# A change to a kernel

A Trainium2 kernel in raw Bass. Each change is traced through the code before it is run; then its result is given, and at the end why.

## The inputs

From the reference program:

~~~python
D_MODEL = 1024
BATCH = 1
SEQ = 256
DEPTH = 2
MEM_LEN = 256
EPS = 1e-6
CONV_A_WIDTH = D_MODEL // 2
CONV_A_KERNEL = 31
DIL_PATTERNS = ((128, 1), (512, 4), (2048, 16))
DIL_GROUPS = len(DIL_PATTERNS)
DIL_HEADS = 4
DIL_HEAD_DIM = 64
DIL_WIDTH = DIL_GROUPS * DIL_HEADS * DIL_HEAD_DIM
DIL_OUT = DIL_HEADS * DIL_HEAD_DIM
BLOCK = 128
SC_WIDTH = D_MODEL // 2
SC_KERNEL = 3
N_BRANCH = 3
OFF_A = 0
OFF_Q = OFF_A + 2 * CONV_A_WIDTH
OFF_K = OFF_Q + DIL_WIDTH
OFF_V = OFF_K + DIL_WIDTH
OFF_CB = OFF_V + DIL_WIDTH
OFF_CC = OFF_CB + SC_WIDTH
OFF_CH = OFF_CC + SC_WIDTH
OFF_G = OFF_CH + SC_WIDTH
N_IN = OFF_G + N_BRANCH * D_MODEL
XATTN_HEADS = 4
XATTN_HEAD_DIM = D_MODEL // XATTN_HEADS
D_FF = ((8 * D_MODEL // 3 + 255) // 256) * 256
N_EXPERTS = 8
TOP_K = 2
MOE_FF = 7 * D_MODEL // 2
N_DENSE = (DEPTH + 1) // 2
N_MOE = DEPTH // 2
kernel_name = "hybrid_conv_dilated_shortconv_moe_block"
_drawn_inputs = setup_inputs
def setup_inputs(seed: int = 0) -> dict:
    key = jax.random.key(seed)
    ks = iter(jax.random.split(key, 40))
    def nrm(shape, scale):
        return jax.random.normal(next(ks), shape, jnp.float32) * scale
    def gain(shape):
        return 1.0 + nrm(shape, 0.02)
    L = DEPTH
    return {
        "x": nrm((BATCH, SEQ, D_MODEL), 1.0),
        "mem": nrm((BATCH, MEM_LEN, D_MODEL), 1.0),
        "norm_mix_g": gain((L, D_MODEL)),
        "w_in": nrm((L, D_MODEL, N_IN), D_MODEL ** -0.5),
        "b_in": nrm((L, N_IN), 0.02),
        "a_conv_w": nrm((L, CONV_A_KERNEL, CONV_A_WIDTH), CONV_A_KERNEL ** -0.5),
        "a_conv_b": nrm((L, CONV_A_WIDTH), 0.02),
        "a_ln_g": gain((L, CONV_A_WIDTH)),
        "a_ln_b": nrm((L, CONV_A_WIDTH), 0.02),
        "a_w_out": nrm((L, CONV_A_WIDTH, D_MODEL), CONV_A_WIDTH ** -0.5),
        "b_w_out": nrm((L, DIL_OUT, D_MODEL), DIL_OUT ** -0.5),
        "c_conv_w": nrm((L, SC_KERNEL, SC_WIDTH), SC_KERNEL ** -0.5),
        "c_w_out": nrm((L, SC_WIDTH, D_MODEL), SC_WIDTH ** -0.5),
        "w_o": nrm((L, D_MODEL, D_MODEL), D_MODEL ** -0.5),
        "norm_x_g": gain((L, D_MODEL)),
        "norm_mem_g": gain((L, D_MODEL)),
        "xq_w": nrm((L, D_MODEL, D_MODEL), D_MODEL ** -0.5),
        "xk_w": nrm((L, D_MODEL, D_MODEL), D_MODEL ** -0.5),
        "xv_w": nrm((L, D_MODEL, D_MODEL), D_MODEL ** -0.5),
        "xo_w": nrm((L, D_MODEL, D_MODEL), D_MODEL ** -0.5),
        "norm_ffn_g": gain((L, D_MODEL)),
        "ffn_w1": nrm((N_DENSE, D_MODEL, D_FF), D_MODEL ** -0.5),
        "ffn_w3": nrm((N_DENSE, D_MODEL, D_FF), D_MODEL ** -0.5),
        "ffn_w2": nrm((N_DENSE, D_FF, D_MODEL), D_FF ** -0.5),
        "moe_router": nrm((N_MOE, D_MODEL, N_EXPERTS), D_MODEL ** -0.5),
        "moe_w1": nrm((N_MOE, N_EXPERTS, D_MODEL, MOE_FF), D_MODEL ** -0.5),
        "moe_w3": nrm((N_MOE, N_EXPERTS, D_MODEL, MOE_FF), D_MODEL ** -0.5),
        "moe_w2": nrm((N_MOE, N_EXPERTS, MOE_FF, D_MODEL), MOE_FF ** -0.5),
        "final_g": gain((D_MODEL,)),
    }
def setup_inputs(seed=0):
    import zlib
    import numpy as np
    out = dict(_drawn_inputs(seed))
    spreads = {}
    factors = {'a_ln_b': 2.807,
     'norm_x_g': 5.042,
     'norm_mem_g': 4.225,
     'final_g': 7.495,
     'norm_ffn_g': 3.41}
    for name, (base, spread) in spreads.items():
        noise = np.random.default_rng([zlib.crc32(name.encode()), seed]).standard_normal(out[name].shape)
        drawn = base * np.exp(spread * noise) if base else spread * noise
        out[name] = __import__('jax').numpy.asarray(drawn.astype(out[name].dtype))
    for name, factor in factors.items():
        out[name] = (out[name] * factor).astype(out[name].dtype)
    return out
~~~

## The kernel

This version passes the check below. Parts that the changes do not touch are left out, as marked.

~~~python
import concourse.bass as bass
from concourse import mybir
from contextlib import ExitStack
F32 = mybir.dt.float32
F32R = mybir.dt.float32r
BF16 = mybir.dt.bfloat16
U32 = mybir.dt.uint32
I32 = mybir.dt.int32
ALU = mybir.AluOpType
ACT = mybir.ActivationFunctionType
AX = mybir.AxisListType
P = 128
D = 1024
S = 256
DB = D // P
TB = S // P
EPS = 1e-6
LAYERS = 2
AW = 512
AB = AW // P
KA, KC = 31, 3
GROUPS, HEADS, DH = 3, 4, 64
XH = 4
FF = 2816
FFB = FF // 256
# ... lines 26 to 31 left out
PLAN = [("agate", 0), ("aval", 0), ("agate", 1), ("aval", 1)]
# ... lines 33 to 38 left out
AT = {what: c for c, what in enumerate(PLAN)}
IN_BLOCK = {"aval": 0, "agate": 2, "q": 4, "k": 7, "v": 10, "cb": 13, "cc": 15, "ch": 17, "ga": 19, "gb": 23, "gc": 27}
C_FFN = len(PLAN)
HEAD_AT = [10, 13, 16, 19]
OT_AT = 23
CONV_C_AT = {17: (0, 1), 20: (2, 3)}
# ... lines 45 to 51 stand in the diff
MOE = BASE[1] + 57
PER_E = 6 * FSTEPS
EXTRAS = 3
# ... lines 55 to 60 stand in the diff
        def sb(name, shape, dt=F32):
            return ctx.enter_context(nc.sbuf_tensor(name, shape, dt))
        def sem(name):
            return ctx.enter_context(nc.semaphore(name))
# ... lines 65 to 67 left out
        h_hl = sb("h_hl", [P, 2, DB, S], F32R)
        act_hl = sb("act_hl", [P, 4096], F32R)
# ... lines 70 to 72 left out
        par = sb("par", [P, 4, P])
        ident = sb("ident", [P, P])
        ones = sb("ones", [P, P])
        mask = sb("mask", [P, GROUPS, S], BF16)
# ... lines 77 to 83 stand in the diff
                size *= s_
# ... lines 85 to 96 left out
        sq, hf = u(0, DB, S), u(2048, DB, S)
        qT, kT = u(0, 6, S), u(1536, 6, S)
        vtok = u(3072, TB, GROUPS * HEADS * DH)
        apad = u(4608, AB, KA - 1 + S)
        aacc, agate = u(5752, AB, S), u(5752, AB, S)
        cb = u(6776, AB, S)
        cpad = u(7800, AB, KC - 1 + S)
        cacc, ccv, asq = u(8832, AB, S), u(8832, AB, S), u(8832, AB, S)
        gates = u(6776, DB, S)
# ... lines 106 to 108 left out
        merged = u(12672, DB, S)
# ... lines 110 to 114 left out
        kx, qx = u(4096, DB, S), u(6144, DB, S)
        vx = u(8192, TB, D)
        probx = u(10240, XH * TB, S)
        pTx = u(12288, XH * TB, S)
        m_hi, m_lo = v(0, DB, S), v(2048, DB, S)
        xg_hi, xg_lo = v(0, DB, S), v(2048, DB, S)
        sil, gf = u(4096, 2, 512), u(5120, 2, 512)
# ... lines 122 to 145 left out
        root_t = wts[:, 10:12]
# ... lines 147 to 164 left out
        lo_ready = sem("lo_ready")
        w_used = sem("w_used")
# ... lines 167 to 171 left out
        x_ready = sem("x_ready")
# ... lines 173 to 176 left out
        rt_ready = sem("rt_ready")
# ... lines 178 to 185 stand in the diff
        gated = sem("gated")
        pads = sem("pads")
# ... lines 188 to 200 left out
        silu_s, g_s, g_hi_s, g_lo_s = sem("silu_s"), sem("g_s"), sem("g_hi_s"), sem("g_lo_s")
# ... lines 202 to 218 left out
        dve_own, fo_own = sem("dve_own"), sem("fo_own")
        round_own = sem("round_own")
        block = ctx.enter_context(nc.Block())
        def local(n):
            lay = int(n >= BASE[1])
            return lay, n - BASE[lay]
        def kind(n):
            return PLAN[local(n)[1]][0]
# ... lines 227 to 233 left out
        def x_at(q, pair):
            return (x_ready, 4 * q - 4 + pair + 1) if q else (in_x[pair // 2], 16)
        def used_words(n):
            return 1024 if local(n)[1] < len(PLAN) and kind(n) == "bout" else CW
# ... lines 238 to 247 stand in the diff
                return x_ready, 12 * lay + (0 if kind(n) == "wo" else 4) + PLAN[c][1] + 1
            dense = [BASE[i] + k for i in range(LAYERS) for k in range(C_FFN) if PLAN[k][0] not in ("wo", "xo")]
            mine = by_vector(n)
            return (out_dve if mine else out_act), sum(1 for m in dense if m <= n and by_vector(m) == mine)
# ... lines 252 to 255 left out
        def _(sp):
            def load(at, src, wait=None, words=CW):
                if wait is not None:
                    sp.wait_ge(lo_ready, wait)
                sp.dma_start(raw[:, at, 0:words], src[:, 0:words]).then_inc(w_raw[at], 16)
            def dense(n):
                load(n % RAW, stream[n], n - RAW + 1 if n >= RAW else None, used_words(n))
            sp.dma_start(par[:], columns).then_inc(in_par, 16)
# ... lines 264 to 417 left out
        def _(act):
# ... lines 419 to 437 left out
            def raw_hi(q, pair):
# ... lines 439 to 443 left out
                ins.then_inc(xg_hi_s, 1)
            def norm_hi(q, pairs=range(4)):
                for pair in pairs:
                    act.wait_ge(hf_ready, 4 * q + pair + 1)
                    act.activation(h_hl[:, 0, 2 * pair:2 * pair + 2, :], hf[:, 2 * pair:2 * pair + 2, :],
                                   ACT.Copy).then_inc(h_hi_s, 1)
# ... lines 450 to 452 left out
            for half in range(2):
# ... lines 454 to 457 left out
                act.activation(whi[:, 0, words], raw[:, 0, words], ACT.Copy).then_inc((c0_hi, hi_ready)[half], 1)
# ... lines 459 to 461 left out
            root(0)
# ... lines 463 to 474 stand in the diff
                if k:
                    act.wait_ge(o_ready, k)
                act.activation(prob0, prob0, ACT.Exp, bias=small[:, 0:1], accum_out=small[:, 4:5])
                act.activation(prob1, prob1, ACT.Exp, bias=small[:, 1:2], accum_out=small[:, 5:6])\
                   .then_inc(pr_ready, 1)
            def head_pT(lay, h):
# ... lines 481 to 483 left out
                act.activation(pT1[:, 2, :], bank[6][:, 0:256], ACT.Copy).then_inc(pT_ready, 1)
            def post(n):
                lay, c = local(n)
                b = BASE[lay]
                what, i = PLAN[c]
                act.wait_ge(w_used, n + 1)
                if what in IN_BLOCK:
# ... lines 491 to 515 stand in the diff
                    if lay == 0:
                        raw_hi(2, i)
                    squares(3 * lay + 2, i)
                if c == C_AT:
                    act.wait_ge(c_f, lay + 1)
                    act.activation(c_hi, cacc, ACT.Copy).then_inc(c_hi_s, 1)
# ... lines 522 to 524 left out
                if c == OT_AT:
                    act.wait_ge(oT_done, lay + 1)
                    act.activation(o_hi, bank[4][:].rearrange("p (a b) -> p a b", a=2), ACT.Copy).then_inc(o_hi_s, 1)
                if c == AT["aout", 1]:
                    for half in range(2):
                        act.activation(m_hi[:, 4 * half:4 * half + 4, :], hf[:, 4 * half:4 * half + 4, :],
                                       ACT.Copy).then_inc(m_hi_s, 1)
                if c == AT["ga", 3]:
                    for pair in range(4):
                        act.wait_ge(gated, 8 * lay + 4 + pair + 1)
# ... lines 535 to 552 left out
                if c == AT["xv", 3]:
                    for i in range(4):
                        act.wait_ge(xpv_done, 4 * lay + i + 1)
                        act.activation(h_hl[:, 0, 2 * i:2 * i + 2, :], bank[4 + i][:].rearrange("p (a b) -> p a b", a=2),
                                       ACT.Copy).then_inc(xo_hi_s, 1)
# ... lines 558 to 564 left out
            def after_split(n):
                lay, c = local(n)
                if unscaled(n) and PLAN[c][0] == "agate":
                    i = PLAN[c][1]
                    s_, val = taken(n)
                    act.wait_ge(s_, val)
                    for k in range(2):
                        to = agate[:, 2 * i + k, :]
                        ins = act.activation(to, to, ACT.Sigmoid, bias=bias(lay, 2 * (IN_BLOCK["agate"] + i) + k))
# ... lines 574 to 579 stand in the diff
                        act.activation(msq[:, 2 * k:2 * k + 2, :], memhat[:, 2 * k:2 * k + 2, :],
                                       ACT.Square).then_inc(msq_ready, 1)
                if n == 6:
                    act.wait_ge(mss_done, 1)
                    s_, val = taken(3)
                    act.wait_ge(s_, val)
                    act.activation(rstd[:], bank[7][:, 0:256], ACT.Sqrt, bias=small[:, 32:33]).then_inc(mrt_ready, 1)
# ... lines 587 to 592 left out
                if c == LN_AT[1]:
                    act.wait_ge(ln_st, 2 * lay + 2)
                    act.activation(rstd[:], bank[LN_BANK[1]][:, 0:256], ACT.Sqrt, scale=float(D) / AW,
                                   bias=small[:, 32:33]).then_inc(ln_rt, 1)
                if c == LN_AT[1] + 1:
                    act.wait_ge(ln_y, lay + 1)
                    for k in range(AB):
                        ins = act.activation(asq[:, k, :], aacc[:, k, :], ACT.Silu,
                                             scale=par[:, 3, A_LG + 4 * lay + k:A_LG + 4 * lay + k + 1],
                                             bias=par[:, 3, A_LB + 4 * lay + k:A_LB + 4 * lay + k + 1])
                    ins.then_inc(a_f, 1)
                    act.wait_ge(a_f, lay + 1)
                    act.activation(a_hi, asq, ACT.Copy).then_inc(a_hi_s, 1)
                if c == MEM_AT[0]:
                    for half in range(2):
# ... lines 608 to 620 stand in the diff
                b = BASE[lay]
                for n in range(b + SPLIT, b + C_FFN):
# ... lines 623 to 625 left out
                if lay == 0:
# ... lines 627 to 630 left out
                            split(f + k)
# ... lines 632 to 641 stand in the diff
                    steps(0, True)
# ... lines 643 to 649 stand in the diff
                        raw_hi(3, i)
# ... lines 651 to 655 left out
                else:
                    for n in range(MOE - SPLIT, MOE):
                        post(n)
                        split(n + SPLIT)
            act.wait_ge(ss_done, 6)
            act.activation(root_t, bank[3][:, 0:2], ACT.Sqrt, bias=small[:, 32:33]).then_inc(rt_ready, 1)
            def token_rows():
                act.wait_ge(rl_ready, 1)
                for at, i in enumerate(ROW_ORDER):
                    act.wait_ge(ht_done, at + 1)
                    act.activation(htok[:, i // 2, 512 * (i % 2):512 * (i % 2) + 512], bank[ROW_BANK[i]][:], ACT.Copy,
                                   scale=root_t[:, i // 2:i // 2 + 1]).then_inc(ht_ready, 1)
# ... lines 668 to 675 left out
            def experts(r):
                first = MOE + NE * PER_E * r
                def gathered(count):
                    for k in range(2):
                        act.wait_ge((ga_half, ga_done)[k], count)
                        act.activation(he_hi[:, 512 * k:512 * k + 512], bank[2 + k][:], ACT.Copy).then_inc(he_hi_s, 1)
# ... lines 682 to 780 left out
        def _(dve):
            own = [0]
            def mine(ins):
                own[0] += 1
                ins.then_inc(dve_own, 1)
            def settled():
                dve.wait_ge(dve_own, own[0])
# ... lines 788 to 829 left out
            for half in range(2):
# ... lines 831 to 834 left out
                dve.tensor_tensor(wlo[:, 0, words], raw[:, 0, words], whi[:, 0, words].bitcast(F32), ALU.subtract)\
                   .then_inc((c0_lo, lo_ready)[half], 1)
            split(1)
            reciprocal_root(0)
# ... lines 839 to 846 stand in the diff
                    k, c = divmod(taps[0] - KA * AB * lay, AB)
                    w = par[:, 1 + lay, 4 * k + c:4 * k + c + 1]
                    src = apad[:, c, k:k + S]
# ... lines 850 to 857 left out
            def conv_c_ops(lay, blocks):
                for k in range(KC):
                    for c in blocks:
                        at = C_CW + 12 * lay + 4 * k + c
                        w = par[:, 3, at:at + 1]
                        src = cpad[:, c, k:k + S]
# ... lines 864 to 892 left out
            def gate_out(n, k):
                what, i = PLAN[local(n)[1]]
                to = (merged if what == "cout" else gates)[:, 4 * i + 2 * k:4 * i + 2 * k + 2, :]
                return dve.tensor_tensor(to, bank[2 * (n % 2) + k][:].rearrange("p (a b) -> p a b", a=2), to, ALU.mult)
            def add_out(pair):
                to = merged[:, 2 * pair:2 * pair + 2, :]
                dve.tensor_tensor(to, gates[:, 2 * pair:2 * pair + 2, :], to, ALU.add).then_inc(gated, 1)
            def post(n):
# ... lines 901 to 903 left out
                src = bank[2 * (n % 2)]
                dve.wait_ge(w_used, n + 1)
                if what == "agate" and unscaled(n):
# ... lines 907 to 934 stand in the diff
                                      vbias[:, 256 * i:256 * i + 256].unsqueeze(1).to_broadcast([P, TB, 256]), ALU.add)\
                       .then_inc(out_dve, 1)
                elif what in ("wo", "xo"):
# ... lines 938 to 940 left out
                    if what == "xo" and lay:
                        s_, val = taken(n)
                        dve.wait_ge(s_, val)
                        for k in (2 * i, 2 * i + 1):
                            ins = dve.tensor_scalar(hf[:, k, :], xT[:, k, :], par[:, 3, gain(5) + k:gain(5) + k + 1],
                                                    None, ALU.mult)
                        ins.then_inc(hf_ready, 1)
# ... lines 948 to 955 stand in the diff
                    if what != "cout":
                        s_, val = taken(n)
                        dve.wait_ge(s_, val)
# ... lines 959 to 962 left out
                elif (what, i) == ("ga", 3):
                    s_, val = taken(n)
                    dve.wait_ge(s_, val)
# ... lines 966 to 1052 left out
                if c == AT["xv", 3]:
                    for i in range(4):
                        dve.wait_ge(xo_hi_s, 4 * lay + i + 1)
                        dve.tensor_tensor(h_hl[:, 1, 2 * i:2 * i + 2, :], bank[4 + i][:].rearrange("p (a b) -> p a b", a=2),
                                          h_hl[:, 0, 2 * i:2 * i + 2, :].bitcast(F32), ALU.subtract).then_inc(xo_lo_s, 1)
                if c == AT["xo", 3] and lay == 0:
                    raw_lo(2, 3)
                    split(b + C_FFN + 2)
# ... lines 1061 to 1081 stand in the diff
                lay, c = local(n)
                if unscaled(n) and c < 2:
                    normalise(3 * lay, True, (2 * c, 2 * c + 1))
            for lay in range(LAYERS):
# ... lines 1086 to 1090 left out
                if lay == 0:
# ... lines 1092 to 1097 left out
                            raw_lo(2, 2)
# ... lines 1099 to 1107 stand in the diff
                    steps(0, True)
# ... lines 1109 to 1114 stand in the diff
                        if i < 3:
                            dve.wait_ge(ff_done, i + 1)
                        else:
                            dve.wait_ge(w_used, BASE[1])
                        xb = xT[:, 2 * i:2 * i + 2, :]
                        dve.tensor_tensor(xb, bank[4 + i][:].rearrange("p (a b) -> p a b", a=2), xb, ALU.add)\
                           .then_inc(x_ready, 1)
# ... lines 1122 to 1303 left out
        def _(pe):
            def three(o, st, mv, start, stop, **kw):
                pe.matmul(o, st[0], mv[0], start=start, stop=False, **kw)
                pe.matmul(o, st[0], mv[1], start=False, stop=False, **kw)
                return pe.matmul(o, st[1], mv[0], start=False, stop=stop, **kw)
            def wt(n, k, cols, at, width):
# ... lines 1310 to 1315 stand in the diff
                lay, c = local(n)
                if c >= 2:
                    s_, val = taken(n - 2)
                    pe.wait_ge(s_, val)
            def chunk_in(n, parts_ready=None, midway=None, of=h_parts):
                if n == 0:
                    pe.wait_ge(c0_lo, 1)
                else:
                    pe.wait_ge(lo_ready, n + 1)
                free(n)
                for o in range(2):
                    if o and midway:
                        midway()
                    for k in range(DB):
                        if n == 0 and o == 0 and k == DB // 2:
# ... lines 1331 to 1338 stand in the diff
                free(n)
                for t in range(TB):
                    for k in range(DB):
# ... lines 1342 to 1344 left out
                ins.then_inc(w_used, 1)
            def chunk_mem(n):
                pe.wait_ge(lo_ready, n + 1)
# ... lines 1348 to 1355 stand in the diff
                free(n)
                for o in range(4):
                    if o == 2 and midway:
# ... lines 1359 to 1362 left out
                ins.then_inc(w_used, 1)
# ... lines 1364 to 1367 left out
            def norm_pair(q, pair):
                if q in SUMMED and pair < 3:
                    if pair == 2:
                        pe.wait_ge(sq_sum, 5 * SUMMED.index(q) + 5)
# ... lines 1372 to 1378 left out
            def norm(q):
                for pair in range(4):
                    norm_pair(q, pair)
# ... lines 1382 to 1419 left out
            def route_pair(pair):
# ... lines 1421 to 1423 left out
                for k in (2 * pair, 2 * pair + 1):
                    for t in range(TB):
                        ins = pe.matmul(bank[7][:, 256 + NE * t:256 + NE * t + NE], hf[:, k, P * t:P * t + P],
                                        router[:, k, :], start=k == 0 and t == 0, stop=k == DB - 1, skip_group_check=True)
                if pair == 3:
                    ins.then_inc(lt_done, 1)
                pe.wait_ge(sq_ready, 20 + pair + 1)
                for k in (2 * pair, 2 * pair + 1):
                    for t in range(TB):
                        ins = pe.matmul(bank[3][:, t:t + 1], sq[:, k, P * t:P * t + P], ones[:, 0:1],
                                        start=k == 0 and t == 0, stop=k == DB - 1, skip_group_check=True)
                if pair == 3:
                    ins.then_inc(ss_done, 1)
            for lay in range(LAYERS):
                b = BASE[lay]
                for c, (what, i) in enumerate(PLAN):
# ... lines 1440 to 1442 left out
                    if n == 7:
                        pe.wait_ge(msq_sum, 4)
                        stat(msq[:, 0:DB:2, :], DB // 2).then_inc(mss_done, 1)
# ... lines 1446 to 1533 left out
                    else:
# ... lines 1535 to 1550 stand in the diff
                        pe.wait_ge(g_lo_s, steps)
                        for o in range(DB):
                            for k in range(2):
                                hid = tuple(a[j][:, 256 * k:256 * k + 256] for a in (g_hi, g_lo))
                                ins = three(bank[4 + o // 2][:, 256 * (o % 2):256 * (o % 2) + 256],
                                            wt(n0, k, D, P * o, P), hid, False, False,
                                            skip_group_check=True)
# ... lines 1558 to 1565 stand in the diff
                        pe.matmul(bank[4 + o][:], zeros[:, 0:P], zeros, start=True, stop=False, skip_group_check=True)
# ... lines 1567 to 1575 stand in the diff
                        steps(i, False)
                    down(f + 3 * FFB - 1, f + 3 * FFB, FFB, (FFB - 1) % 2, True)
# ... lines 1578 to 1650 left out
                def up(c, e, o):
                    n0 = first + c
                    half = c % 2
                    pe.wait_ge(lo_ready, PER_E * e + n0 + 1)
                    for k in range(4):
                        tok = tuple(a[:, P * (4 * half + k):P * (4 * half + k) + P] for a in (he_hi, he_lo))
                        ins = three(o, tok, wt(n0, k, 512, 0, 512), half == 0 and k == 0, half == 1 and k == 3)
                    ins.then_inc(w_used, 1)
# ... lines 1659 to 1783 left out
    for lay in range(LAYERS):
# ... lines 1785 to 1787 left out
        for c, (what, i) in enumerate(PLAN):
# ... lines 1789 to 1828 left out
    for lay in range(LAYERS):
        put(1 + lay, 0, inputs["a_conv_w"][lay])
    for at, name in ((G_MIX, "norm_mix_g"), (G_X, "norm_x_g"), (G_MEM, "norm_mem_g"), (G_FFN, "norm_ffn_g"),
                     (A_CB, "a_conv_b"), (A_LG, "a_ln_g"), (A_LB, "a_ln_b"), (C_CW, "c_conv_w")):
# ... lines 1833 to 1854 left out
~~~

## The check

Each version is built for the chip and then run in the instruction-level simulator with its race detector on. The run must end, and the outputs must be finite and agree with the reference within bounds. A version can fail by a data race, a semaphore race, a deadlock, NaN or inf, wrong values, a read of memory that it has not written, or a refusal by the build. The simulator fills memory that was never written with NaN and refuses most reads of bytes that still belong to an earlier tile.

## Change 1, to the kernel above

~~~diff
--- before.py
+++ after.py
@@ -45,7 +45,7 @@
 C_AT = 21
 LN_AT = (29, 30)
 MEM_AT = (32, 33, 35)
-CONV_A_AT = dict(zip(range(3, 28), (6, 8, 8, 8, 8, 8, 8, 3, 4, 6, 3, 6, 8, 3, 0, 0, 3, 0, 0, 6, 3, 5, 8, 8, 4)))
+CONV_A_AT = dict(zip(range(3, 28), (6, 6, 6, 4, 6, 6, 6, 3, 4, 6, 4, 6, 9, 3, 0, 6, 5, 0, 5, 6, 3, 6, 6, 6, 6)))
 BASE = [0, 57 + 3 * FFB]
 WT_BANK, FINAL_BANK = (0, 1, 4, 5), (2, 3, 7, 0)
 ROW_ORDER, ROW_BANK, XT_BANK = (0, 2, 1, 3), (1, 4, 5, 6), (0, 7, 7, 7)
@@ -55,6 +55,8 @@
 EXTRA = MOE + NE * PER_E - EXTRAS
 SUMMED = (0, 1, 2, 3, 4)
 UNSCALED = (0, 2, 3)
+WIDE = ("q", "k", "cb", "cc", "ch", "gc", "gb", "ga", "xk", "wo", "xq", "xo")
+GATES = [what for what in PLAN if what[0] in ("gc", "gb", "ga") and what != ("ga", 3)]
 G_MIX, G_X, G_MEM, G_FFN, A_CB, A_LG, A_LB, C_CW = 0, 16, 32, 48, 64, 72, 80, 88
 def trunk(nc, x_cols, mem_cols, columns, b_in, moe_router, final_g, stream, out):
     with ExitStack() as ctx:
@@ -77,7 +79,8 @@
         rstd = sb("rstd", [P, S])
         router = sb("router", [P, DB, NE])
         small = sb("small", [P, 36])
-        bank = [ctx.enter_context(nc.psum_tensor(f"bank{i}", [P, 512], F32)) for i in range(8)]
+        psum = ctx.enter_context(nc.psum_tensor("psum", [P, 8, 512], F32))
+        bank = [psum[:, i, :] for i in range(8)]
         def u(at, *shape):
             size = 1
             for s_ in shape:
@@ -178,8 +181,9 @@
         hf_ready = sem("hf_ready")
         h_hi_s = sem("h_hi_s")
         h_lo_s = sem("h_lo_s")
-        xg_hi_s, xg_lo_s, a_sig, gate_raw, ff_done = (
-            sem(s_) for s_ in ("xg_hi_s", "xg_lo_s", "a_sig", "gate_raw", "ff_done"))
+        xg_hi_s, xg_lo_s, a_sig, sig, half_s, gate_half, up_half, gate_raw, up_raw, ff_done = (
+            sem(s_) for s_ in ("xg_hi_s", "xg_lo_s", "a_sig", "sig", "half_s", "gate_half", "up_half", "gate_raw", "up_raw",
+                               "ff_done"))
         mf_ready, m_early_s, m_hi_s, m_lo_s = sem("mf_ready"), sem("m_early_s"), sem("m_hi_s"), sem("m_lo_s")
         out_act = sem("out_act")
         out_dve = sem("out_dve")
@@ -238,10 +242,25 @@
         def unscaled(n):
             lay, c = local(n)
             return 3 * lay in UNSCALED and c < 4
+        def wide(n):
+            what = PLAN[local(n)[1]]
+            return what[0] in WIDE and what not in (("ga", 3), ("xk", 0), ("xo", 3))
+        def halves(n):
+            two = psum[:, 2 * (n % 2):2 * (n % 2) + 2, :]
+            return two[:, :, 0:256], two[:, :, 256:512]
+        def summed(n):
+            return wide(n) and kind(n) not in ("wo", "xo")
+        def half_at(n):
+            return sum(1 for i in range(LAYERS) for k in range(C_FFN) if BASE[i] + k <= n and summed(BASE[i] + k))
+        def whole(lay, what, i):
+            return {"q": qT, "k": kT, "cb": cb, "cc": ccv, "ch": cpad[:, :, KC - 1:], "gc": merged, "gb": gates, "ga": gates,
+                    "xk": kx, "xq": qx}[what][:, 2 * i:2 * i + 2, :]
+        def gate_at(lay, what):
+            return len(GATES) * lay + GATES.index(what) + 1
         def gain(q):
             return (G_MIX, G_X, G_FFN)[q % 3] + 8 * (q // 3)
         def by_vector(n):
-            return kind(n) in ("aval", "ch", "v", "cout", "bout", "aout") or (unscaled(n) and kind(n) == "agate")
+            return wide(n) or kind(n) in ("agate", "aval", "v", "cout", "bout", "aout")
         def taken(n):
             lay, c = local(n)
             if kind(n) in ("wo", "xo"):
@@ -463,12 +482,6 @@
             split(2)
             def bias(lay, cblock):
                 return par[:, 0, 62 * lay + cblock:62 * lay + cblock + 1]
-            def take(n, dst, func, lay, block_):
-                src = bank[2 * (n % 2)]
-                for i in range(2):
-                    ins = act.activation(dst[i], src[:, 256 * i:256 * i + 256], func,
-                                         bias=bias(lay, 2 * block_ + i))
-                ins.then_inc(out_act, 1)
             def head_exp(lay, h):
                 k = 4 * lay + h
                 act.wait_ge(mx_ready, k + 1)
@@ -491,25 +504,31 @@
                     blk = IN_BLOCK[what] + i
                 if what == "agate" and unscaled(n):
                     pass
-                elif what == "agate":
-                    take(n, [agate[:, 2 * i + k, :] for k in range(2)], ACT.Sigmoid, lay, blk)
-                elif what in ("cb", "cc"):
-                    dst = cb if what == "cb" else ccv
-                    take(n, [dst[:, 2 * i + k, :] for k in range(2)], ACT.Identity, lay, blk)
-                elif what in ("q", "k"):
-                    dst = qT if what == "q" else kT
-                    take(n, [dst[:, 2 * i + k, :] for k in range(2)], ACT.Identity, lay, blk)
-                elif what == "gc":
-                    take(n, [merged[:, 2 * i + k, :] for k in range(2)], ACT.Sigmoid, lay, blk)
-                elif what in ("gb", "ga"):
+                elif summed(n):
+                    if what == "ch":
+                        act.wait_ge(pads, 2 * (lay + 1))
                     if what == "ga":
                         act.wait_ge(gated, 8 * lay + i + 1)
-                    take(n, [gates[:, 2 * i + k, :] for k in range(2)], ACT.Sigmoid, lay, blk)
-                elif what in ("xk", "xq", "xv"):
-                    src = bank[2 * (n % 2)][:].rearrange("p (a b) -> p a b", a=2)
-                    dst = {"xk": kx[:, 2 * i:2 * i + 2, :], "xq": qx[:, 2 * i:2 * i + 2, :],
-                           "xv": vx[:, :, 256 * i:256 * i + 256]}[what]
-                    act.activation(dst, src, ACT.Copy).then_inc(out_act, 1)
+                    first, to = halves(n)[0], whole(lay, what, i)
+                    if what in ("xk", "xq"):
+                        act.activation(to, first, ACT.Copy).then_inc(half_s, 1)
+                    else:
+                        for k in range(2):
+                            ins = act.activation(to[:, k, :], first[:, k, :], ACT.Identity, bias=bias(lay, 2 * blk + k))
+                        ins.then_inc(half_s, 1)
+                elif (what, i) == ("ga", 3):
+                    act.wait_ge(gated, 8 * lay + i + 1)
+                    src = bank[2 * (n % 2)]
+                    for k in range(2):
+                        ins = act.activation(gates[:, 2 * i + k, :], src[:, 256 * k:256 * k + 256], ACT.Sigmoid,
+                                             bias=bias(lay, 2 * blk + k))
+                    ins.then_inc(out_act, 1)
+                elif (what, i) == ("xk", 0):
+                    act.activation(kx[:, 0:2, :], bank[2 * (n % 2)][:].rearrange("p (a b) -> p a b", a=2), ACT.Copy)\
+                       .then_inc(out_act, 1)
+                elif what == "xv":
+                    act.activation(vx[:, :, 256 * i:256 * i + 256], bank[2 * (n % 2)][:].rearrange("p (a b) -> p a b", a=2),
+                                   ACT.Copy).then_inc(out_act, 1)
                 elif what == "wo":
                     squares(3 * lay + 1, i)
                 elif what == "xo":
@@ -574,6 +593,11 @@
                     ins.then_inc(a_sig, 1)
                 if unscaled(n) and c < 2:
                     norm_hi(3 * lay, (2 * c, 2 * c + 1))
+                if wide(n) and PLAN[c] in GATES:
+                    what, i = PLAN[c]
+                    s_, val = taken(n)
+                    act.wait_ge(s_, val)
+                    act.activation(whole(lay, what, i), whole(lay, what, i), ACT.Sigmoid).then_inc(sig, 1)
                 if n == 3:
                     act.wait_ge(in_mem, 16)
                     for k in range(4):
@@ -608,13 +632,12 @@
                         act.wait_ge(mf_ready, 2 * lay + half + 1)
                         act.activation(m_early[:, 4 * half:4 * half + 4, :], hf[:, 4 * half:4 * half + 4, :],
                                        ACT.Copy).then_inc(m_early_s, 1)
-            def ffn_act(i, j, f0, first=False):
-                if first:
-                    act.wait_ge(gate_raw, 1)
-                    act.activation(sil[:, j, :], sil[:, j, :], ACT.Silu).then_inc(silu_s, 1)
-                else:
-                    act.wait_ge(w_used, f0)
-                    act.activation(sil[:, j, :], bank[2 * j + 1][:], ACT.Silu).then_inc(silu_s, 1)
+            def ffn_half(to, at, used, done):
+                act.wait_ge(w_used, used)
+                act.activation(to.rearrange("p (a b) -> p a b", a=2), psum[:, at:at + 2, 0:256], ACT.Copy).then_inc(done, 1)
+            def ffn_act(i, j):
+                act.wait_ge(gate_raw, i + 1)
+                act.activation(sil[:, j, :], sil[:, j, :], ACT.Silu).then_inc(silu_s, 1)
                 act.wait_ge(g_s, i + 1)
                 act.activation(g_hi[j], gf[:, j, :], ACT.Copy).then_inc(g_hi_s, 1)
             for lay in range(LAYERS):
@@ -632,10 +655,17 @@
                     def steps(i, first):
                         for c in range(6):
                             n0 = f + 2 + c
+                            if c == 1 and not first:
+                                ffn_half(sil[:, 0, :], 0, 6 * i + f, gate_half)
                             if c == 2:
-                                ffn_act(2 * i, 0, 6 * i + f + 2, first)
+                                if not first:
+                                    ffn_half(gf[:, 0, :], 2, 6 * i + f + 1, up_half)
+                                ffn_act(2 * i, 0)
                             if c == 4:
-                                ffn_act(2 * i + 1, 1, 6 * i + n0 - 2)
+                                ffn_half(sil[:, 1, :], 0, 6 * i + f + 3, gate_half)
+                            if c == 5:
+                                ffn_half(gf[:, 1, :], 2, 6 * i + f + 4, up_half)
+                                ffn_act(2 * i + 1, 1)
                             if c or not first:
                                 split_at(raw[:, n0 % RAW, :], w_raw[n0 % RAW], 16 * i + 16 * (n0 // RAW + 1), n0,
                                          6 * i + n0 - SPLIT + 1)
@@ -643,7 +673,9 @@
                     with act.Fori(1, (FFB - 1) // 2) as i:
                         steps(i, False)
                     split(f + 3 * FFB - 1)
-                    ffn_act(FFB - 1, 0, f + 3 * FFB - 2)
+                    ffn_half(sil[:, 0, :], 0, f + 3 * FFB - 3, gate_half)
+                    ffn_half(gf[:, 0, :], 2, f + 3 * FFB - 2, up_half)
+                    ffn_act(FFB - 1, 0)
                     split(BASE[1])
                     split(BASE[1] + 1)
                     for i in range(4):
@@ -839,8 +871,14 @@
             split(2)
             def residual(n, lay, pair):
                 xb = xT[:, 2 * pair:2 * pair + 2, :]
-                dve.tensor_tensor(xb, bank[2 * (n % 2)][:].rearrange("p (a b) -> p a b", a=2), xb, ALU.add)\
-                   .then_inc(x_ready, 1)
+                if wide(n):
+                    first, second = halves(n)
+                    mine(dve.tensor_tensor(xb, first, xb, ALU.add))
+                    settled()
+                    dve.tensor_tensor(xb, second, xb, ALU.add).then_inc(x_ready, 1)
+                else:
+                    dve.tensor_tensor(xb, bank[2 * (n % 2)][:].rearrange("p (a b) -> p a b", a=2), xb, ALU.add)\
+                       .then_inc(x_ready, 1)
             taps = [0, 0]
             def conv_a_ops(lay, count):
                 for _ in range(count):
@@ -907,28 +945,27 @@
                     settled()
                     dve.tensor_tensor(agate[:, 2 * i:2 * i + 2, :], src[:].rearrange("p (a b) -> p a b", a=2),
                                       rstd[:].unsqueeze(1).to_broadcast([P, 2, S]), ALU.mult).then_inc(out_dve, 1)
-                elif what in ("aval", "ch"):
+                elif what == "aval":
                     dve.wait_ge(pads, 2 * (lay + 1))
-                    if unscaled(n):
-                        dve.tensor_tensor(apad[:, 2 * i:2 * i + 2, KA - 1:], src[:].rearrange("p (a b) -> p a b", a=2),
-                                          rstd[:].unsqueeze(1).to_broadcast([P, 2, S]), ALU.mult).then_inc(out_dve, 1)
+                    dve.tensor_tensor(apad[:, 2 * i:2 * i + 2, KA - 1:], src[:].rearrange("p (a b) -> p a b", a=2),
+                                      rstd[:].unsqueeze(1).to_broadcast([P, 2, S]), ALU.mult).then_inc(out_dve, 1)
+                    s_, val = taken(n)
+                    dve.wait_ge(s_, val)
+                    dve.wait_ge(a_sig, 2 * lay + i + 1)
+                    for k in range(2):
+                        dst = apad[:, 2 * i + k, KA - 1:]
+                        col = 62 * lay + 2 * (IN_BLOCK[what] + i) + k
+                        mine(dve.scalar_tensor_tensor(dst, dst, par[:, 0, col:col + 1], agate[:, 2 * i + k, :],
+                                                      op0=ALU.add, op1=ALU.mult))
+                elif summed(n):
+                    to = whole(lay, what, i)
+                    dve.wait_ge(half_s, half_at(n))
+                    dve.tensor_tensor(to, halves(n)[1], to, ALU.add).then_inc(out_dve, 1)
+                    if what == "ch":
                         s_, val = taken(n)
                         dve.wait_ge(s_, val)
-                        dve.wait_ge(a_sig, 2 * lay + i + 1)
-                    else:
-                        s_, val = taken(n - 1)
-                        dve.wait_ge(s_, val)
-                    for k in range(2):
-                        at = 2 * i + k
-                        dst = apad[:, at, KA - 1:] if what == "aval" else cpad[:, at, KC - 1:]
-                        gate = (agate if what == "aval" else ccv)[:, at, :]
-                        col = 62 * lay + 2 * (IN_BLOCK[what] + i) + k
-                        ins = dve.scalar_tensor_tensor(dst, dst if unscaled(n) else src[:, 256 * k:256 * k + 256],
-                                                       par[:, 0, col:col + 1], gate, op0=ALU.add, op1=ALU.mult)
-                        if unscaled(n):
-                            mine(ins)
-                    if not unscaled(n):
-                        ins.then_inc(out_dve, 1)
+                        mine(dve.tensor_tensor(to, to, ccv[:, 2 * i:2 * i + 2, :], ALU.mult))
+                        settled()
                 elif what == "v":
                     dve.wait_ge(in_vb, 16 * (lay + 1))
                     dve.tensor_tensor(vtok[:, :, 256 * i:256 * i + 256], src[:].rearrange("p (a b) -> p a b", a=2),
@@ -948,8 +985,7 @@
                 elif what in ("cout", "bout", "aout"):
                     gate = {"cout": "gc", "bout": "gb", "aout": "ga"}[what]
                     alone = (what, i) == ("aout", 1)
-                    s_, val = taken(b + AT[gate, 2 if alone else 2 * i + 1])
-                    dve.wait_ge(s_, val)
+                    dve.wait_ge(sig, gate_at(lay, (gate, 2 if alone else 2 * i + 1)))
                     if not alone:
                         mine(gate_out(n, 1))
                     gate_out(n, 0).then_inc(out_dve, 1)
@@ -1061,21 +1097,29 @@
                     dve.memset(zerosf, 0.0).then_inc(z_ready, 1)
                     reciprocal_root(2)
                     normalise(2, True)
-            def ffn_dve(i, j, first=False):
+            def ffn_gate(i, j, used=None, first=False):
+                to = sil[:, j, :].rearrange("p (a b) -> p a b", a=2)
                 if first:
-                    scale = rstd[:].unsqueeze(1).to_broadcast([P, 2, S])
-                    pair = [t[:].rearrange("p (a b) -> p a b", a=2) for t in (bank[1], bank[0])]
-                    dve.wait_ge(w_used, BASE[0] + C_FFN + 1)
-                    dve.tensor_tensor(sil[:, j, :].rearrange("p (a b) -> p a b", a=2), pair[0], scale, ALU.mult)\
-                       .then_inc(gate_raw, 1)
-                    dve.wait_ge(w_used, BASE[0] + C_FFN + 2)
-                    mine(dve.tensor_tensor(gf[:, j, :].rearrange("p (a b) -> p a b", a=2), pair[1], scale, ALU.mult))
-                    settled()
-                    dve.wait_ge(silu_s, 1)
-                    dve.tensor_tensor(gf[:, j, :], gf[:, j, :], sil[:, j, :], ALU.mult).then_inc(g_s, 1)
+                    dve.wait_ge(w_used, used)
+                    ins = dve.tensor_tensor(to, bank[1][:].rearrange("p (a b) -> p a b", a=2),
+                                            rstd[:].unsqueeze(1).to_broadcast([P, 2, S]), ALU.mult)
                 else:
-                    dve.wait_ge(silu_s, i + 1)
-                    dve.tensor_tensor(gf[:, j, :], bank[2 * j][:], sil[:, j, :], ALU.mult).then_inc(g_s, 1)
+                    dve.wait_ge(gate_half, i)
+                    ins = dve.tensor_tensor(to, psum[:, 0:2, 256:512], to, ALU.add)
+                ins.then_inc(gate_raw, 1)
+            def ffn_dve(i, j, used=None, first=False):
+                to = gf[:, j, :].rearrange("p (a b) -> p a b", a=2)
+                if first:
+                    dve.wait_ge(w_used, used)
+                    ins = dve.tensor_tensor(to, bank[3][:].rearrange("p (a b) -> p a b", a=2),
+                                            rstd[:].unsqueeze(1).to_broadcast([P, 2, S]), ALU.mult)
+                else:
+                    dve.wait_ge(up_half, i)
+                    ins = dve.tensor_tensor(to, psum[:, 2:4, 256:512], to, ALU.add)
+                ins.then_inc(up_raw, 1)
+                dve.wait_ge(up_raw, i + 1)
+                dve.wait_ge(silu_s, i + 1)
+                dve.tensor_tensor(gf[:, j, :], gf[:, j, :], sil[:, j, :], ALU.mult).then_inc(g_s, 1)
                 dve.wait_ge(g_hi_s, i + 1)
                 dve.tensor_tensor(g_lo[j], gf[:, j, :], g_hi[j].bitcast(F32), ALU.subtract).then_inc(g_lo_s, 1)
             def after_split(n):
@@ -1099,9 +1143,13 @@
                     def steps(i, first):
                         for c in range(6):
                             n0 = f + 2 + c
+                            if c == 1:
+                                ffn_gate(2 * i, 0, f + 1, first)
                             if c == 2:
-                                ffn_dve(2 * i, 0, first)
+                                ffn_dve(2 * i, 0, f + 2, first)
                             if c == 4:
+                                ffn_gate(2 * i + 1, 1)
+                            if c == 5:
                                 ffn_dve(2 * i + 1, 1)
                             if c or not first:
                                 split_at(raw[:, n0 % RAW, :], n0, 6 * i + n0 + 1)
@@ -1109,6 +1157,7 @@
                     with dve.Fori(1, (FFB - 1) // 2) as i:
                         steps(i, False)
                     split(f + 3 * FFB - 1)
+                    ffn_gate(FFB - 1, 0)
                     ffn_dve(FFB - 1, 0)
                     split(BASE[1])
                     for i in range(4):
@@ -1310,6 +1359,10 @@
                 return tuple(w[:, n % SPLIT, k * cols + at:k * cols + at + width] for w in (whi, wlo))
             def parts(hi, lo, k):
                 return hi[:, k, :], lo[:, k, :]
+            def both(o, st, mv, start, stop):
+                pe.matmul(o[:].rearrange("p (a b) -> p a b", a=2), st[0], mv, start=start, stop=False)
+                return pe.matmul(o[:, 0:256], st[1], mv[:, 0, :], start=False, stop=stop)
+            m_both = act_hl[:].rearrange("p (a b c) -> p a b c", a=2, b=DB)
             h_parts, xg_parts = (h_hl[:, 0, :, :], h_hl[:, 1, :, :]), (xg_hi, xg_lo)
             h_hi, h_lo = h_parts
             def free(n):
@@ -1331,8 +1384,12 @@
                             pe.wait_ge(lo_ready, 1)
                         if parts_ready and o == 0 and k % 2 == 0:
                             pe.wait_ge(parts_ready[0], parts_ready[1] + k // 2 + 1)
-                        ins = three(bank[2 * (n % 2)][:, 256 * o:256 * o + 256], wt(n, k, 256, 128 * o, 128),
-                                    parts(*of, k), k == 0, k == DB - 1)
+                        if wide(n):
+                            ins = both(bank[2 * (n % 2) + o], wt(n, k, 256, 128 * o, 128), h_hl[:, :, k, :],
+                                       k == 0, k == DB - 1)
+                        else:
+                            ins = three(bank[2 * (n % 2)][:, 256 * o:256 * o + 256], wt(n, k, 256, 128 * o, 128),
+                                        parts(*of, k), k == 0, k == DB - 1)
                 ins.then_inc(w_used, 1)
             def chunk_tok(n, hi, lo):
                 pe.wait_ge(lo_ready, n + 1)
@@ -1348,8 +1405,12 @@
                 free(n)
                 for o in range(2):
                     for k in range(DB):
-                        ins = three(bank[2 * (n % 2)][:, 256 * o:256 * o + 256], wt(n, k, 256, 128 * o, 128),
-                                    parts(m_hi, m_lo, k), k == 0, k == DB - 1)
+                        if wide(n):
+                            ins = both(bank[2 * (n % 2) + o], wt(n, k, 256, 128 * o, 128), m_both[:, :, k, :],
+                                       k == 0, k == DB - 1)
+                        else:
+                            ins = three(bank[2 * (n % 2)][:, 256 * o:256 * o + 256], wt(n, k, 256, 128 * o, 128),
+                                        parts(m_hi, m_lo, k), k == 0, k == DB - 1)
                 ins.then_inc(w_used, 1)
             def chunk_out(n, hi, lo, kb, midway=None):
                 pe.wait_ge(lo_ready, n + 1)
@@ -1535,16 +1596,25 @@
                         chunk_in(n)
                 if lay == 0:
                     f = b + C_FFN
-                    def up(n0, value, bk, of=h_parts, parts_ready=None, midway=None):
-                        pe.wait_ge(lo_ready, value)
+                    def first_up(n0, bk, midway=None):
+                        pe.wait_ge(lo_ready, n0 + 1)
                         for o in range(2):
                             if o and midway:
                                 midway()
                             for k in range(DB):
-                                if parts_ready and o == 0 and k % 2 == 0:
-                                    pe.wait_ge(parts_ready[0], parts_ready[1] + k // 2 + 1)
+                                if midway and o == 0 and k % 2 == 0:
+                                    pe.wait_ge(xg_lo_s, 4 * UNSCALED.index(2) + k // 2 + 1)
                                 ins = three(bank[bk][:, 256 * o:256 * o + 256], wt(n0, k, 256, 128 * o, 128),
-                                            parts(*of, k), k == 0, k == DB - 1)
+                                            parts(*xg_parts, k), k == 0, k == DB - 1)
+                        ins.then_inc(w_used, 1)
+                    def up(n0, value, bk, evicted, count, first=False):
+                        pe.wait_ge(lo_ready, value)
+                        pe.wait_ge(evicted, count)
+                        for o in range(2):
+                            for k in range(DB):
+                                if first and o == 0 and k % 2 == 0:
+                                    pe.wait_ge(h_lo_s, 8 + k // 2 + 1)
+                                ins = both(bank[bk + o], wt(n0, k, 256, 128 * o, 128), h_hl[:, :, k, :], k == 0, k == DB - 1)
                         ins.then_inc(w_used, 1)
                     def down(n0, value, steps, j, last=False):
                         pe.wait_ge(lo_ready, value)
@@ -1558,8 +1628,8 @@
                             if last and o % 2 and o < DB - 1:
                                 ins.then_inc(ff_done, 1)
                         ins.then_inc(w_used, 1)
-                    up(f, f + 1, 1, xg_parts, (xg_lo_s, 4 * UNSCALED.index(2)), lambda: norm(2))
-                    up(f + 1, f + 2, 0, xg_parts)
+                    first_up(f, 1, lambda: norm(2))
+                    first_up(f + 1, 3)
                     pe.wait_ge(z_ready, 1)
                     pe.wait_ge(rt_ready, 3)
                     for o in range(4):
@@ -1567,9 +1637,8 @@
                     def steps(i, first):
                         for j in (1, 2):
                             c = 3 * (j - 1)
-                            bk = 2 * (j % 2)
-                            up(f + 2 + c, 6 * i + f + 3 + c, bk + 1, parts_ready=(h_lo_s, 8) if first and j == 1 else None)
-                            up(f + 3 + c, 6 * i + f + 4 + c, bk)
+                            up(f + 2 + c, 6 * i + f + 3 + c, 0, gate_raw, 2 * i + j, first and j == 1)
+                            up(f + 3 + c, 6 * i + f + 4 + c, 2, up_raw, 2 * i + j)
                             down(f + 4 + c, 6 * i + f + 5 + c, 2 * i + j, (j - 1) % 2)
                     steps(0, True)
                     with pe.Fori(1, (FFB - 1) // 2) as i:
~~~

### Trace

1. The hunks in order.
 - `CONV_A_AT` is redistributed. `WIDE` and `GATES` are new.
 - Eight bank tensors become one `psum` [P,8,512], with `bank[i] = psum[:, i, :]`.
 - Semaphores `sig`, `half_s`, `gate_half`, `up_half`, `up_raw` are added, with helpers `wide`, `halves`, `summed`, `half_at`, `whole`, `gate_at`. `by_vector` grows.
 - ACT `post` copies the first half. `after_split` applies the sigmoid.
 - The FFN on ACT and DVE is split into halves.
 - `residual` uses two adds, `ch` is summed and then multiplied, and gate consumers wait on `sig`.
 - PE gets `both`, wide branches in two chunk routines, `first_up` on banks 1 and 3, and `up` on bank pairs (0,1) and (2,3).

2. Convolution counts. New: 6+6+6+4+6+6+6=40, then 3+4+6+4+6+9+3=35, then 0+6+5+0+5+6+3=25, then 24, for 124 = 31*4 over 25 keys. Old: also 124. All taps are issued.

3. Arithmetic of `both`. The first matmul puts `st[0]*hi` in columns 0:256 and `st[0]*lo` in 256:512, which is 512 fp32 and one bank. The second adds `st[1]*hi` to 0:256. The halves sum to the three products of `three`. The start flag clears the bank once at k=0 and both ranges are written then; the Trainium skill's PSUM page says a start clears bits over the whole 2 KiB bank. The closing flag stands on a matmul that writes 0:256 only; that page says the last flag has no effect on the chip.

4. Evictions of wide chunks. ACT reads [:,:,0:256] and increments `half_s`. DVE waits `half_at(n)`, then reads 256:512 with one PSUM input and increments `out_dve`. The two engines never read one bank together. `half_at` counts in program order on ACT, so each value is unique. `free(n)` waits for the DVE add two chunks back, which follows the ACT read.

5. Biases and gates. q, k, cb, cc, ch and gates get the bias in the first half only, once. The sigmoid waits `taken(n)`, and `sig` rises 11 per layer. `aout` 1 uses ga 2 while ga 3 remains on ACT with `out_act`. For `ch`, the add's `taken(n)` also covers the preceding cc add in the same `out_dve` count. The multiply is settled afterwards.

6. Does `both` with `h_hl` ignore `of` wrongly? The narrow early chunks read `xg_parts`, and agate and aval are outside `WIDE`. `xo` parts are written into `h_hl`. `m_both` covers 4096 columns as [2,8,256], matching m_hi at 0 and m_lo at 2048. The calls for wo are left out.

7. FFN counts, with f=57.
 - Trip i=1, c=1: ACT waits `w_used` 63, so chunk 62 (gate 2) is done. At c=2 it waits 64, so chunk 63 (up 2) is done.
 - c=4 waits 66 for gate chunk 65; c=5 waits 67 for up chunk 66.
 - Last: gate chunk 86 needs 87 = f+30, and up chunk 87 needs 88. Both match.
 - `gate_half` and `up_half` start at step 1, so `wait_ge(gate_half, i)` agrees.

8. FFN buffer reuse. `gf[:,0]` is rewritten by ACT at i=1 after `w_used` 64. PE passed down chunk 61 before that, and chunk 61 waited `g_lo_s` 1, so the old reader finished. For `gf[:,1]`, `w_used` 67 passes down chunk 64, which waited `g_lo_s` 2. `sil` is protected by ACT's earlier `g_s` wait. PE's pairs wait `gate_raw` and `up_raw` at 2i+j, each raised after both halves are read. No cycle appears: gate 2i+1 needs only gate 2i, raised at c=1.

9. Banks at the end of layer 0. If xo 0..3 are chunks 53..56, as C_FFN=57 suggests, xo 2 (chunk 55) uses banks 2 and 3, and xo 3 is narrow on bank 0. `first_up(f, 1)` needs residual 54, which `free(56)` waited for. `first_up(f+1, 3)` needs residual 55. The first `first_up` waits `xg_lo_s` 8, raised by `raw_lo(2, 3)` after xo 3's residual. Closed.

10. Banks at the end of layer 1. BASE[1]=90, so xo 0..3 are 143..146. Chunk 145 (xo 2) is now wide: 2*(145%2)=2, so it writes banks 2 and 3. Its DVE residual reads `psum[:, 2:4, :]`. Before the change, xo 2 touched bank 2 only and bank 3 was free. What else uses bank 3 here? `route_pair` does: `pe.matmul(bank[3][:, t:t + 1], sq..., start=k == 0 and t == 0`.

11. Waits in front of that write. The printed one is `pe.wait_ge(sq_ready, 20 + pair + 1)`, value 21 for pair 0. It tells of the squares of pair 0, which follow residual 143 and not residual 145. Chunk 146's `free` reaches `taken(144)` only. Its `lo_ready` wait asks for split 146, which does not show that residual 145 is done. So PE may start the bank 3 group while DVE has still to read chunk 145's second output block there. The write also lands in columns 0 and 1, part of the data that the first add reads. If `route_pair(0)` were placed before chunk 145 instead, the chunk's start at k=0 in bank 3 would overwrite the running sums.

12. Could an unseen line close it? Three lines at the top of `route_pair` and its call sites are left out. A wait on pair 2's or pair 3's residual there would close it. The bank 7 logits need only hf of the same pair, so nothing printed calls for one. In layer 0 the matching hazard is closed by `xg_lo_s` 8; here no printed counterpart exists.

13. Weighing. Arithmetic, counts, FFN reuse and layer 0 banks hold. The riskiest new access is the layer 1 residual of xo 2 reading bank 3 against `route_pair(0)` writing it, with no printed wait joining them. The forecast is a PSUM data race there, with a considerable chance that an unprinted wait closes it.

Verdict before the run: it fails with a data race (chance of passing: 52 in 100).

### Result

The version failed with a data race.

~~~text
PsumBankConflict: PSUM bank conflict (core 0): DVE READ(psum) and the earlier PE WRITE(psum) both use PSUM bank 3, partitions 0-31, and nothing orders them: the earlier instruction is PE instruction #5787 and engine DVE is only synchronized with PE instructions through #5779.
Prior Instruction I-12002 :  PE Matmult out=[dt.float32@psum_set+1537:[[4096, 128], [1, 1]]] in=[dt.float32@ones_set:[[128, 128], [1, 1]], dt.float32@U_set+896:[[14720, 128], [1, 128]]] start_tensor_calc=False stop_tensor_calc=False tile_size=(128, 128) tile_position=(0, 0) 
Current Instruction I-5481 : DVE TensorTensor wait:S[w_used]>=146 out=[dt.float32@xT_set+1024:[[2048, 128], [1, 512]]] in=[dt.float32@psum_set+1024:[[4096, 128], [512, 2], [1, 256]], dt.float32@xT_set+1024:[[2048, 128], [1, 512]]] op=AluOpType.add  update:S[dve_own]++1
~~~

## Why change 1 failed

Another version passed the same check. Against the failing version:

~~~diff
--- before.py
+++ after.py
@@ -48,7 +48,7 @@
 CONV_A_AT = dict(zip(range(3, 28), (6, 6, 6, 4, 6, 6, 6, 3, 4, 6, 4, 6, 9, 3, 0, 6, 5, 0, 5, 6, 3, 6, 6, 6, 6)))
 BASE = [0, 57 + 3 * FFB]
 WT_BANK, FINAL_BANK = (0, 1, 4, 5), (2, 3, 7, 0)
-ROW_ORDER, ROW_BANK, XT_BANK = (0, 2, 1, 3), (1, 4, 5, 6), (0, 7, 7, 7)
+ROW_ORDER, ROW_BANK, XT_BANK = (0, 2, 1, 3), (2, 4, 5, 1), (0, 7, 7, 7)
 MOE = BASE[1] + 57
 PER_E = 6 * FSTEPS
 EXTRAS = 3
@@ -690,7 +690,7 @@
                         post(n)
                         split(n + SPLIT)
             act.wait_ge(ss_done, 6)
-            act.activation(root_t, bank[3][:, 0:2], ACT.Sqrt, bias=small[:, 32:33]).then_inc(rt_ready, 1)
+            act.activation(root_t, bank[6][:, 0:2], ACT.Sqrt, bias=small[:, 32:33]).then_inc(rt_ready, 1)
             def token_rows():
                 act.wait_ge(rl_ready, 1)
                 for at, i in enumerate(ROW_ORDER):
@@ -1491,7 +1491,7 @@
                 pe.wait_ge(sq_ready, 20 + pair + 1)
                 for k in (2 * pair, 2 * pair + 1):
                     for t in range(TB):
-                        ins = pe.matmul(bank[3][:, t:t + 1], sq[:, k, P * t:P * t + P], ones[:, 0:1],
+                        ins = pe.matmul(bank[6][:, t:t + 1], sq[:, k, P * t:P * t + P], ones[:, 0:1],
                                         start=k == 0 and t == 0, stop=k == DB - 1, skip_group_check=True)
                 if pair == 3:
                     ins.then_inc(ss_done, 1)
~~~

The change makes layer 1's `("xo", 2)` wide. That is chunk 90 + 55 = 145, so `halves(145)` is `psum[:, 2:4, :]`, banks 2 and 3. I-5481 is `mine(dve.tensor_tensor(xb, first, xb, ALU.add))`: it waits `w_used` 146, reads from offset 1024 with step 512 and count 2, and writes xT+1024, pair 2.

I-12002 writes 1537 = 3*512 + 1, bank 3 column 1, from U+896 = 3*256 + 128, so k=3, t=1: `route_pair(1)`. Its `pe.wait_ge(sq_ready, 20 + pair + 1)` is 22, about pair 1's squares, not residual 145. DVE is synchronised only through #5779, and nothing makes PE wait for DVE. In the passing kernel, `bank[2 * (n % 2)]` kept xo 2 in bank 2 alone.

Hunk 3 moves the sums to bank 6 and hunk 2 moves their reader. Hunk 1 takes the token rows off bank 6. This removes the shared bank, a cure.

The deciding rule is the message's and the Trainium skill's PSUM page: two engines on one bank and quadrant need ordering. By that page a chip is harmed, with `PSUM_COLLISION` or wrong reads, and an early write changes data that DVE still needs: I-12002 has its start flag off, so it adds where the written-bit is set (not run).

The trace in hindsight. The right cause was reached. Steps 10 and 11 decided it: chunk 145 holds bank 3 and `sq_ready` says nothing of its residual.

Step 13 is false in "against `route_pair(0)` writing it": offset 896 gives k=3, so the pair is `route_pair(1)`, with value 22.

#5787 - #5779 = 8, the number of matmuls in one `route_pair`. Pair 1 therefore likely follows chunk 145 directly, with pair 0 earlier. Step 11's "So PE may start the bank 3 group" is then likely false as well: the group would have been started by pair 0 before chunk 145, and the racing write only continues it. Step 11's conditional second fault, chunk 145's start overwriting the running sums, is then likely (not run). The passing version lacks it, as the sums sit in bank 6.

The doubt in step 12 is settled: no unprinted wait orders the pair. Steps 11 and 12 rested on left-out call sites.

To carry over. When a matmul output grows from one PSUM bank to two, list every other user of the second bank near each such chunk, the last layer's included, and find the wait that makes the next PE write follow the evicting read.
